# A change to a kernel

A Trainium2 kernel in raw Bass. Each change is traced through the code before it is run; then its result is given, and at the end why.

## The inputs

From the reference program:

~~~python
D_MODEL = 1024
BATCH = 1
SEQ = 512
DEPTH = 2
HEAD_DIM = 64
EPS = 1e-6
N_BRANCH = 3
CONV_WIDTH = D_MODEL
CONV_KERNEL = 31
RET_HEADS = 4
RET_QK_DIM = D_MODEL // RET_HEADS
RET_V_DIM = 2 * RET_QK_DIM
RET_CHUNK = 128
RET_THETA = 10000.0
ATTN_HEADS = D_MODEL // HEAD_DIM
ATTN_KV_HEADS = 4
ATTN_WINDOW = 128
ATTN_BLOCK = 128
ROPE_THETA = 500000.0
ROPE_DIM = HEAD_DIM // 4
IN_SPLITS = (
    2 * CONV_WIDTH,
    CONV_WIDTH,
    RET_HEADS * RET_QK_DIM,
    RET_HEADS * RET_QK_DIM,
    RET_HEADS * RET_V_DIM,
    RET_HEADS * RET_V_DIM,
    ATTN_HEADS * HEAD_DIM,
    ATTN_KV_HEADS * HEAD_DIM,
    ATTN_KV_HEADS * HEAD_DIM,
    ATTN_HEADS * HEAD_DIM,
    N_BRANCH * D_MODEL,
)
IN_WIDTH = sum(IN_SPLITS)
DEPTH_2 = 1
CHUNK = 64
GM_BLOCK = 128
GM_GROUP_DIM = 128
GM_WIDTH = D_MODEL
GM_GROUPS = GM_WIDTH // GM_GROUP_DIM
HG_DK = 128
HG_DV = 128
HG_HEADS = D_MODEL // 128
HG_KWIDTH = HG_HEADS * HG_DK
HG_WIDTH = HG_HEADS * HG_DV
HG_CHUNK = 16
def setup_inputs(seed=0):
    out = dict(first_inputs(seed))
    for name, value in second_inputs(seed + 1).items():
        if name != "x":
            out[name + "_2"] = value
    return out
def setup_inputs(seed=0):
    import zlib
    import numpy as np
    out = dict(_drawn_inputs(seed))
    spreads = {}
    factors = {'conv_b': 3.066,
     'conv_ln_g': 5.144,
     'conv_ln_b': 5.909,
     'q_norm_g': 8.0,
     'k_norm_g': 8.0,
     'attn_sink': 8.0}
    for name, (base, spread) in spreads.items():
        noise = np.random.default_rng([zlib.crc32(name.encode()), seed]).standard_normal(out[name].shape)
        drawn = base * np.exp(spread * noise) if base else spread * noise
        out[name] = __import__('jax').numpy.asarray(drawn.astype(out[name].dtype))
    for name, factor in factors.items():
        out[name] = (out[name] * factor).astype(out[name].dtype)
    return out
~~~

## The kernel

This version passes the check below. Parts that the changes do not touch are left out, as marked.

~~~python
import concourse.bass as bass
from concourse import mybir
from contextlib import ExitStack
P = 128
T = 512
PRIMED = 1
D = 1024
NT = D // P
DEPTH = 2
TAPS = 31
PAD = TAPS // 2
PARTNER = [r + 8 if r < 8 else r - 8 if r < 16 else r for r in range(32)]
# ... lines 13 to 26 left out
ALPHA = 2.0 ** 0.25
# ... lines 28 to 32 left out
    (0, 0), (4, 4), (6, 6), (18, 21), (22, 26), (25, 35), (29, 39), (31, 41), (35, 45), (37, 47))
BLOCK_G = DEPTH * LAYER_GROUPS
BLOCK_U = DEPTH * LAYER_USES + 1
HG, GM_V, HG_OUT, GM_U, GM_OUT, MIX_OUT, PLE = (0, 8, 10, 14, 16, 20, 22)
N_SLABS = 4 * BLOCK_G + 4 * 22 + 2 + 8 + 2 * 22 + 8 * 3
N_PLAIN = 4 * (BLOCK_G + PLE) + 10
# ... lines 39 to 55 stand in the diff
    return 5 * p + 1 + n
def load_of(p, up):
    return 2 * p + up + 8 * (p // 8)
def load_out(g, i):
    return 2 * min(8 * g + 8, PAIRS) + 8 * g + i
LOADS = 2 * PAIRS + 8 * len(FF_GROUPS)
# ... lines 62 to 73 left out
U_SIZE = 14208
U_A, U_B, U_C, U_VT, U_SG, U_T, U_VF, U_DT = 0, 2048, 4096, 6144, 8192, 10240, 12288, 13312
def build(nc, ins, out, xsave):
    f32, f32r, i16, i32 = mybir.dt.float32, mybir.dt.float32r, mybir.dt.int16, mybir.dt.int32
    A = mybir.ActivationFunctionType
    O = mybir.AluOpType
    AX = mybir.AxisListType.X
    ctx = ExitStack()
    with ctx:
        def sb(name, shape, dt=f32):
            return ctx.enter_context(nc.sbuf_tensor(name, shape, dt))
        raw = sb("raw", [P, 2, NT * P])
        whi = sb("whi", [P, 4, NT * P], f32r)
        wlo = sb("wlo", [P, 4, NT * P], f32r)
        hhi = sb("hhi", [P, NT, T], f32r)
        hlo = sb("hlo", [P, NT, T], f32r)
        z_plain = nc.alloc_sbuf_tensor_at("z_plain", [P, 2, NT * T], f32, offset=nc.sbuf_base - 8 * NT * T)
        zhi = sb("zhi", [P, NT, T], f32r)
# ... lines 92 to 98 stand in the diff
        ones_r = sb("ones_r", [P, P], f32r)
        ones = sb("ones", [P, P])
        blk64 = sb("blk64", [P, P])
        blk64_r = sb("blk64_r", [P, P], f32r)
        vec = sb("vec", [P, NVEC])
        vec2 = sb("vec2", [P, NVEC2])
# ... lines 105 to 109 left out
        U = sb("U", [P, U_SIZE])
        Ur = nc.alloc_sbuf_tensor_at("Ur", [P, U_SIZE], f32r, offset=nc.sbuf_base - 4 * U_SIZE)
        gem = ctx.enter_context(nc.psum_tensor("gem", [P, 4, T], f32))
        xp = ctx.enter_context(nc.psum_tensor("xp", [P, 4, T], f32))
        H = ((hhi, hlo), (zhi, zlo), (zhi, zlo))
        Z = ((zhi, zlo), (hhi, hlo), (hhi, hlo))
# ... lines 116 to 124 left out
        QK, OT, ST, SG, TT, VF = (tiles(U_A, 4), tiles(U_B, 4), tiles(U_C, 4), tiles(U_SG, 4),
                                  tiles(U_T, 4), tiles(U_VF, 2))
        VT = tiles(U_VT, 4)
        VHI, VLO = (Ur[:, a:a + 4 * T].rearrange("p (a b) -> p a b", a=4) for a in (U_A, U_C))
        SUMS = tuple(Ur[:, a:a + T] for a in (U_VF, U_VF + T))
        DT = U[:, U_DT:U_DT + 896]
# ... lines 131 to 138 left out
        PB = [[U[:, U_T:U_T + T], U[:, U_T + T:U_T + 2 * T]],
# ... lines 140 to 150 left out
        KE, QD, VFH, SMK = (U[:, n * T:(n + 1) * T] for n in (8, 9, 10, 13))
        KT, VTK = tiles(11 * T, 4, P), tiles(12 * T, 4, P)
        KES, QDS = (dict(zip(SEGMENTS, [first] + [U[:, n * T:(n + 1) * T] for n in rest]))
                    for first, rest in ((KE, (14, 16, 18)), (QD, (15, 17, 19))))
        SS = tiles(20 * T, 3, P)
        at, DEC, KF, QF = 21 * T, {}, {}, {}
        for w in SEGMENTS:
            DEC[w], KF[w], QF[w] = (U[:, a:a + T // w] for a in range(at, at + 3 * T // w, T // w))
            at += 3 * T // w
        OH, OSQ, HT = (U[:, n * T:(n + 1) * T] for n in (22, 23, 24))
        VG = XC = tiles(0, 8)
        MG2 = PL = tiles(U_C, 8)
        SGB = tiles(U_SG, 4)
        GW = U[:, U_SG + 1024:U_SG + 2048].rearrange("p (a b) -> p a b", a=NT)
# ... lines 165 to 183 stand in the diff
        def raw_of(p, m):
# ... lines 185 to 193 stand in the diff
        NEGLG, NSK, DW = sm[:, 0:8], sm[:, 8:24], sm[:, 24:56]
        EPS, EPS5, ONE = sm[:, 56:57], sm[:, 57:58], sm[:, 58:59]
        MX, DEN = sm[:, 59:63], sm[:, 63:67]
        NM, RSUM, ES = ([sm[:, c:c + 4], sm[:, c + 4:c + 8]] for c in (67, 83, 91))
        REC = [sm[:, c:c + 4] for c in (99, 103, 107)]
        VS, VM = sm[:, 67:71], sm[:, 71:75]
        EPS64 = rsq[:, 64:65]
        LB, OML, NBF, LBT = lbs[:, 0:8], lbs[:, 8:16], lbs[:, 16:24], lbs[:, 24:40]
        def key_parts(L, pr):
            return tuple(t[:, 6 + pr, :] for t in Z[L])
        def query_parts(L, p):
            return tuple(t[:, (p + 4) % 6, :] for t in Z[L])
# ... lines 206 to 209 left out
        def sem(name):
            return ctx.enter_context(nc.semaphore(name))
        raw_in = [sem(f"raw_in{i}") for i in range(2)]
        hi_done, lo_done, slab_done = sem("hi_done"), sem("lo_done"), sem("slab_done")
        evac = [sem(f"evac{b}") for b in range(4)]
        const_in, x_in, x_out, tab_in, vec_in = (sem(n) for n in ("const_in", "x_in", "x_out", "tab_in", "vec_in"))
        x_first = [sem(f"x_first{i}") for i in range(4)]
        gm_in, gb_in, p_in, out_done = (sem(n) for n in ("gm_in", "gb_in", "p_in", "out_done"))
        consts, passed = sem("consts"), sem("passed")
        sq_ready, sq_added, sq_sum, ssq, rstd = (sem(n) for n in ("sq_ready", "sq_added", "sq_sum", "ssq", "rstd"))
        ln_part, ln_mean, ln_cent, ln_rest, ln_off, ln_dsq, ln_var, ln_mul, ln_hi, ln_out = (sem(n) for n in (
            "ln_part", "ln_mean", "ln_cent", "ln_rest", "ln_off", "ln_dsq", "ln_var", "ln_mul", "ln_hi", "ln_out"))
        ds_ready, far_ready = sem("ds_ready"), sem("far_ready")
        e_in, e_hi, e_ready, e_done, e_out, e_back = (sem(n) for n in (
            "e_in", "e_hi", "e_ready", "e_done", "e_out", "e_back"))
        h_ready, z_ready = sem("h_ready"), sem("z_ready")
        rs_ready, scaled, yr_clear = sem("rs_ready"), sem("scaled"), sem("yr_clear")
        p_hi, n_made, n_hi = sem("p_hi"), sem("n_made"), sem("n_hi")
        layer_done, out_ready, p_done = sem("layer_done"), sem("out_ready"), sem("p_done")
        lg_ready, dt_arg, dt_ready, roped = sem("lg_ready"), sem("dt_arg"), sem("dt_ready"), sem("roped")
        v_done, v_sums, v_ready, score_done, st_ready = (sem(n) for n in (
            "v_done", "v_sums", "v_ready", "score_done", "st_ready"))
        qk_high, qk_ready, v_mean, v_high, st_mul, st_high = (sem(n) for n in (
            "qk_high", "qk_ready", "v_mean", "v_high", "st_mul", "st_high"))
        vt_done, vt_ready = sem("vt_done"), sem("vt_ready")
        pv_done, o_ready, conv_done = sem("pv_done"), sem("o_ready"), sem("conv_done")
        osq, ossq, ovar, orstd = (sem(n) for n in ("osq", "ossq", "ovar", "orstd"))
        k_high, k_ready, x_high, x_ready = sem("k_high"), sem("k_ready"), sem("x_high"), sem("x_ready")
        a_sq, a_low, a_ssq, a_rs, a_kn, a_rope = (sem(n) for n in (
            "a_sq", "a_low", "a_ssq", "a_rs", "a_kn", "a_rope"))
        s_done, m_ready, p_exp, r_ready, p_ready0, p_ready1 = (sem(n) for n in (
            "s_done", "m_ready", "p_exp", "r_ready", "p_ready0", "p_ready1"))
        t_done, t_ready, ao_done, ao_read, th_ready = (sem(n) for n in (
            "t_done", "t_ready", "ao_done", "ao_read", "th_ready"))
        csum, cmean, cssq, cvar, crstd, cn, cs = (sem(n) for n in (
            "csum", "cmean", "cssq", "cvar", "crstd", "cn", "cs"))
        lb_arg, lb_exp, lb_ready = (sem(n) for n in ("lb_arg", "lb_exp", "lb_ready"))
        f_ready, lf_ready, scan_done, gap_ready, eb_ready, gap_exp, ke_ready, qd_ready = (sem(n) for n in (
            "f_ready", "lf_ready", "scan_done", "gap_ready", "eb_ready", "gap_exp", "ke_ready", "qd_ready"))
        klev_ready, lev_ready = sem("klev_ready"), sem("lev_ready")
        hg_t, hg_tr, hg_sc, hg_sel, hg_p, hg_up, hg_inter = (sem(n) for n in (
            "hg_t", "hg_tr", "hg_sc", "hg_sel", "hg_p", "hg_up", "hg_inter"))
        hg_osq, hg_var, hg_rstd = sem("hg_osq"), sem("hg_var"), sem("hg_rstd")
        ones_ready = sem("ones_ready")
        merged_in, merged_hi = sem("merged_in"), sem("merged_hi")
        vn_ready, vn_t, vnt_ready, gm_done, gm_read = (sem(n) for n in (
            "vn_ready", "vn_t", "vnt_ready", "gm_done", "gm_read"))
        sg_used = sem("sg_used")
# ... lines 258 to 263 stand in the diff
        block = ctx.enter_context(nc.Block())
        def apart(eng):
            eng.sem_inc(passed, 1)
        @block.sync
        def _(sp):
            W = ins["slabs"]
            sp.dma_start(raw[:, 0, :], W[0]).then_inc(raw_in[0], 16)
            for i in range(4):
                sp.dma_start(XN[:, 2 * i:2 * i + 2, :], ins["x"][:, 2 * i:2 * i + 2, :]).then_inc(x_first[i], 16)
            sp.dma_start(raw[:, 1, :], W[1]).then_inc(raw_in[1], 16)
            with sp.Fori(1, N_PLAIN // 2) as g:
                for s in range(2):
                    sp.wait_ge(lo_done, g * 2 + (s - 1))
                    sp.dma_start(raw[:, s, :], W[g * 2 + s]).then_inc(raw_in[s], 16)
            def load(q):
                sp.dma_start(RAWS[PLACE[q]], W[N_PLAIN + q]).then_inc(f_in[PLACE[q]], 16)
            def release_pair(p, up):
                sp.wait_ge(f_lo, pool_low(p, A22 if up else A12))
                sp.wait_ge(f_sum, 4 * p + 4)
            def release_out(g, i):
                sp.wait_ge(f_lo, pool_out(g, i, 1))
            for g, n in enumerate(FF_GROUPS):
                for i in range(n):
                    p = STARTS[g] + i
                    for up in range(2):
                        if p == 0:
                            sp.wait_ge(lo_done, N_PLAIN - 1 + up)
                        elif p == 1:
                            sp.wait_ge(h_ready, 16 * DEPTH + 18)
                        elif i < 2:
                            release_out(g - 1, 4 + 2 * i + up)
                        else:
                            release_pair(p - 2, up)
                        load(load_of(p, up))
# ... lines 298 to 305 left out
            for n, i in enumerate(LAST_ORDER):
                sp.wait_ge(out_ready, n + 1)
                sp.dma_start(out[i], yr[:, i, :]).then_inc(out_done, 16)
            sp.wait_ge(out_done, 16 * NT)
            sp.wait_ge(x_out, 16 * (DEPTH - 1))
        @block.gpsimd
        def _(pool):
# ... lines 313 to 317 left out
            pool.memset(cv[:, :, 0:PAD], 0.0).then_inc(consts, 1)
            pool.memset(cv[:, :, PAD + T:VW], 0.0).then_inc(consts, 1)
            def low(G, k):
                pool.wait_ge(hi_done, G * 4 + (k + 1))
                for h in range(2):
                    c = slice(h * NT * P // 2, (h + 1) * NT * P // 2)
                    part = pool.tensor_tensor(wlo[:, k % 4, c], raw[:, k % 2, c], whi[:, k % 4, c].bitcast(f32),
                                              O.subtract)
                part.then_inc(lo_done, 1)
            def probabilities(L, t):
                c = t % 3
                pool.wait_ge(r_ready, L * 16 + t // 3 * 2 + c)
                for hf in range(2):
                    last = pool.tensor_scalar(PB[c][hf], PB[c][hf], REC[c][:, hf:hf + 1], None, O.mult)
                last.then_inc(p_ready1, 1)
# ... lines 333 to 342 left out
            at = 0
            for L in range(DEPTH):
# ... lines 345 to 347 left out
                if L:
                    pool.wait_ge(z_ready, L * 40 + PRIMED)
                for h in range(2):
                    pool.memset(yr[:, 4 * h:4 * h + 4, :], 0.0).then_inc(yr_clear, 1)
                    low((clear + h) // 4, (clear + h) % 4)
                lows(clear + 2, first)
                for p in range(9):
                    if p:
                        probabilities(L, 3 * p - 1)
                    if p < 8:
                        low((first + p) // 4, (first + p) % 4)
                        probabilities(L, 3 * p + 1)
                at = first + 8
            lows(at, N_PLAIN)
# ... lines 362 to 374 stand in the diff
        @block.tensor
        def _(pe):
            pe.sem_inc(slab_done, 1)
            pe.wait_ge(consts, 1)
            pe.wait_ge(ones_ready, 1)
            (hhi, hlo), (zhi, zlo) = H[DEPTH], Z[DEPTH]
            def gemm(G, k, outs, first=None):
                pe.wait_ge(lo_done, G * 4 + (k + 1))
                for bank, uses, terms in outs:
                    pe.wait_ge(evac[bank], uses + PRIMED)
                    for n, (r, hi, lo) in enumerate(terms):
                        if first is not None:
                            pe.wait_ge(first[0], first[1] + (n + 1))
                        wh = whi[:, k % 4, r * P:(r + 1) * P]
# ... lines 389 to 420 left out
            def square_sum(n, bank):
                pe.wait_ge(sq_sum, n + 1)
                if n in WHOLE_SUMS:
                    pe.matmul(xp[:, bank, :], ones_r[:, :], SUMS[0], start=True, stop=False)
                    pe.matmul(xp[:, bank, :], ones_r[:, :], SUMS[1], start=False, stop=True).then_inc(ssq, 1)
# ... lines 426 to 428 left out
                pe.matmul(xp[:, bank, :], ones[:, :], TT[:, 1, :], start=False, stop=True).then_inc(ssq, 1)
# ... lines 430 to 443 left out
            def layer(L):
# ... lines 445 to 562 left out
                def a_norm(n):
# ... lines 564 to 570 left out
                    for tb in range(4):
                        at = (n - 2) * 8 + 2 * tb
# ... lines 573 to 591 left out
                def rows(k, a, b):
                    bank, use = (k, u) if k < 4 else (3, u + (k - 3))
# ... lines 594 to 641 left out
                def a_pv(p):
# ... lines 643 to 646 left out
                    for c in range(3):
                        for n, cols in spans(c):
                            lo, hi = max(n - 1, 0), min(n + 2, 4)
                            for j in range(lo, hi):
                                at = cols.start + (j - lo) * P
# ... lines 652 to 859 left out
            Gp, up = BLOCK_G + PLE, BLOCK_U + PLE - 1
            shifted_sums(2, XC[:, 7, :])
            for k in range(2):
                pe.wait_ge(lo_done, Gp * 4 + (k + 1))
                pe.wait_ge(h_ready, 16 * DEPTH + 10)
                for j in range(2):
                    b = (2 * k + j + 2) % 4
                    pe.wait_ge(evac[b], up + 1 + PRIMED)
# ... lines 868 to 874 left out
            abreast(Gp, range(2, 5), up + 2, 16 * DEPTH + 10, k0=2)
            for k in range(5, 10):
                hslab(Gp, k, up + 2, k0=2)
            def pair_product(p, m, o, hi, lo, opens=False):
                j = unit(p, m)
                if m in BY_POOL:
                    pe.wait_ge(f_lo, pool_low(p, m))
                else:
                    pe.wait_ge(f_own, own_low(p, m))
                for r in range(4):
                    wh, wl = (half_slot(w, j)[:, r * P:(r + 1) * P] for w in (whi, wlo))
                    pe.matmul(o, wh, hi[:, r, :], start=(opens and r == 0), stop=False, skip_group_check=True)
                    pe.matmul(o, wh, lo[:, r, :], start=False, stop=False, skip_group_check=True)
# ... lines 888 to 918 stand in the diff
                    for r in range(4 * h, min(4 * h + 4, n)):
                        if i == 0:
                            pe.wait_ge(z_ready, Z0 + 24 + STARTS[g] + r + 1 + PRIMED)
                        wh, wl = (half_slot(w, j)[:, (r - 4 * h) * P:(r - 4 * h + 1) * P] for w in (whi, wlo))
                        pe.matmul(o, wh, zhi[:, r, :], start=(r == 0), stop=False)
                        pe.matmul(o, wh, zlo[:, r, :], start=False, stop=False)
                        mm = pe.matmul(o, wl, zhi[:, r, :], start=False, stop=(r == n - 1))
                    mm.then_inc(f_free, 1)
            for g, n in enumerate(FF_GROUPS):
                for p in range(STARTS[g], STARTS[g] + n):
# ... lines 929 to 935 left out
        def _(act):
# ... lines 937 to 940 left out
            def high(G, k, free=True):
# ... lines 942 to 944 left out
                act.activation(whi[:, k % 4, :], raw[:, k % 2, :], A.Copy).then_inc(hi_done, 1)
# ... lines 946 to 948 left out
            def read(k, dst, func, bias=0.0, scale=1.0, bank=None):
                b = k % 4 if bank is None else bank
                act.activation(dst, gem[:, b, :], func, bias=bias, scale=scale).then_inc(evac[b], 1)
# ... lines 952 to 964 left out
            def shifted_root(n):
                act.wait_ge(ln_off, (0, None, 1, 2)[n] + 1)
                act.activation(DSQ, xp[:, 1, :], A.Square, scale=1.0 / D).then_inc(ln_dsq, 1)
                if n == 3:
                    act.activation(DS, xp[:, 1, :], A.Copy, scale=-1.0 / D).then_inc(ds_ready, 1)
# ... lines 970 to 1004 left out
            def layer(L):
                g0, u0 = L * LAYER_GROUPS, L * LAYER_USES
                zhi, zlo = Z[L]
# ... lines 1008 to 1189 left out
                def exps(t):
# ... lines 1191 to 1199 left out
                    for hf in range(2):
                        head, x = C_SINK + t // 12 * 8 + t // 3 % 4 + 4 * hf, slice(hf * k, hf * k + k)
                        last = act.activation(ES[i][:, x], NM[i][:, x], A.Exp, bias=vec[:, head:head + 1])
# ... lines 1203 to 1438 left out
            for i in range(NT):
# ... lines 1440 to 1442 left out
                act.activation(VNT[:, i % 2, :], xp[:, i % 2, :], A.Copy).then_inc(vnt_ready, 1)
# ... lines 1444 to 1452 left out
            for i in range(7):
                act.activation(H[DEPTH][0][:, i, :], MG2[:, i, :], A.Copy).then_inc(merged_hi, 1)
            tick(G, 3)
            act.wait_ge(z_ready, DEPTH * 40 + 16 + PRIMED)
            act.dma_start(GW2, ins["p"]).then_inc(p_in, 16)
            log_exp()
            for i in range(NT):
                high(BLOCK_G + MIX_OUT + i // 4, i % 4 + 3)
                if i == 2:
                    act.wait_ge(z_ready, DEPTH * 40 + 24 + PRIMED)
# ... lines 1463 to 1465 left out
            Gp, up = BLOCK_G + PLE, BLOCK_U + PLE - 1
# ... lines 1467 to 1489 left out
            act.preload_act_table(A.Sigmoid)
            def high_half(j, src, arrived):
                if j >= 8:
                    act.wait_ge(f_free, j - 7)
                else:
                    act.wait_ge(slab_done, N_PLAIN - 4 + j // 2 + 1 + PRIMED)
# ... lines 1496 to 1524 stand in the diff
                elif at < 7 * n + 16:
                    high_out(g, (at - 7 * n) // 2, (at - 7 * n) % 2)
                elif g < 2:
                    high_pair(STARTS[g + 1] + (at - 7 * n - 16) // 7, (at - 7 * n - 16) % 7)
            high_pair(1, A11)
# ... lines 1530 to 1563 stand in the diff
                    for h in range(2):
                        ahead(g, n, 7 * n + 2 * i + h + 8)
                    if g == 2:
                        for j in LN_TURNS[i]:
                            centered(3, j, cv[:, j, 0:T])
            shifted_root(3)
            for n, i in enumerate(LAST_ORDER):
                act.wait_ge(ln_mul, 16 + n + 1)
                ln_whole(i, cv[:, i, 0:T], B_LN2, out_ready)
        @block.vector
        def _(dve):
            tt, ts, stt = dve.tensor_tensor, dve.tensor_scalar, dve.scalar_tensor_tensor
            dve.sem_inc(z_ready, 1)
            dve.sem_inc(ke_ready, 1)
            dve.sem_inc(qd_ready, 1)
            dve.sem_inc(sg_used, 1)
# ... lines 1580 to 1582 left out
            def split(hi, lo, src, count):
                dve.tensor_copy(hi, src)
                dve.drain()
                tt(lo, src, hi.bitcast(f32), O.subtract).then_inc(count, 1)
            def ln_bank(n, i):
                return (2 + i if n == 3 else i) % 4
            def add_square(n, i):
                dve.drain()
                dve.wait_ge(sq_ready, 8 * n + i + 1)
                added = tt(TT[:, 2, :], TT[:, 2, :], TT[:, i % 2, :], O.add)
                if i < 6:
                    added.then_inc(sq_added, 1)
                elif n not in WHOLE_SUMS:
                    added.then_inc(sq_sum, 1)
# ... lines 1597 to 1599 left out
            def ln_tiles(n, src, make, off):
                def lessened(x, by):
                    return stt(x, xp[:, 0, :], -4.0 / (D * by), x, O.mult, O.add)
                def made(i):
                    make(i).then_inc(ln_cent, 1)
                    dve.drain().then_inc(evac[ln_bank(n, i)], 1)
                for i in range(3):
                    make(i).then_inc(evac[ln_bank(n, i)], 1)
                    dve.drain()
                    if i == 1:
                        tt(TT[:, 3, :], src(0), src(1), O.add)
                        dve.drain()
                        split(*mean_parts(n), TT[:, 3, :], ln_part)
                    if n == 0 and i == 2:
                        dve.wait_ge(e_hi, 1)
                        tt(hlo[:, 3:7, :], MG[:, 0:4, :], hhi[:, 3:7, :].bitcast(f32), O.subtract).then_inc(e_ready, 1)
                dve.wait_ge(ln_mean, n + 1)
                for i in range(3):
                    lessened(src(i), 1.0).then_inc(ln_cent, 1)
                lessened(*off(3))
                dve.drain()
                for i in range(3, 7):
                    made(i)
                    first = src(2) if i == 3 else TT[:, 3, :]
                    rest = tt(TT[:, 3, :], first, src(i), O.add)
                    if i == 6:
                        rest.then_inc(ln_rest, 1)
                    lessened(*off(i + 1))
                    for j in ((1,), (2, 3), (4,), (5, 6))[i - 3]:
                        add_square(DEPTH + n, j)
                    dve.drain()
                made(7)
# ... lines 1632 to 1679 left out
            def layer(L):
# ... lines 1681 to 1793 left out
                def mask_scores(hd):
                    dve.wait_ge(dt_ready, L * 4 + hd + 1)
                    for a in range(2):
                        for j in range(2 * a, 2 * a + 2):
                            dve.wait_ge(score_done, L * 16 + hd * 4 + (j + 1))
                            o = xp[:, 2 + j % 2, :]
                            last = tt(o, o, DT[:, 384 - j * P:896 - j * P], O.mult)
# ... lines 1801 to 1822 left out
                def value_lows(hd):
                    for tb in range(4):
                        dve.wait_ge(v_high, L * 16 + hd * 4 + (tb + 1))
                        last = stt(VLO[:, tb, :], VT[:, tb, :], VM[:, tb:tb + 1], VHI[:, tb, :].bitcast(f32),
# ... lines 1827 to 1831 left out
                def gated(hd):
                    dve.drain()
                    dve.wait_ge(orstd, L * 4 + hd + 1)
                    for v in range(0, 4, 2):
                        for w in (v, v + 1):
                            tt(OT[:, w, :], OT[:, w, :], RS, O.mult)
                        dve.drain()
                        for w in (v, v + 1):
                            dve.tensor_copy(zhi[:, w, :], OT[:, w, :])
                        dve.drain()
                        for w in (v, v + 1):
                            tt(zlo[:, w, :], OT[:, w, :], zhi[:, w, :].bitcast(f32), O.subtract).then_inc(z_ready, 1)
# ... lines 1844 to 1952 left out
                def per_head(tile, p, k):
                    at = p // 4 * 8 + p % 4
# ... lines 1955 to 1975 left out
                def normalise(t):
# ... lines 1977 to 1986 left out
                    for hf in range(2):
                        for b, (n, cols) in enumerate(spans(0)):
                            x = PB[0][hf][:, cols]
                            last = ts(x, x, REC[0][:, hf * 2 + b:hf * 2 + b + 1], None, O.mult)
                    last.then_inc(p_ready0, 1)
                def gate(p):
                    dve.wait_ge(th_ready, L * 8 + (p + 1))
                    stt(SG[:, p % 2, :], TH, 1.0, gem[:, 3, :], O.add, O.mult).then_inc(evac[3], 1)
# ... lines 1995 to 2028 left out
                def sum8(get, acc):
                    tt(acc, get(0), get(1), O.add)
                    for i in range(2, NT):
                        dve.drain()
                        last = tt(acc, acc, get(i), O.add)
# ... lines 2034 to 2140 left out
            def el_scan(hd):
# ... lines 2142 to 2144 left out
                last = chunks(BC)[:, :, CHUNK16 - 1:CHUNK16].to_broadcast([P, T // CHUNK16, CHUNK16])
# ... lines 2146 to 2157 left out
            def k_levels():
                dve.tensor_copy(DEC[16], chunks(EB)[:, :, CHUNK16 - 1])
                dve.drain()
                for w in (16, 32, 64):
# ... lines 2162 to 2165 left out
                    last = longer(KES[2 * w], KES[w], KF[w])
                last.then_inc(klev_ready, 1)
            def el_q(hd):
                dve.wait_ge(evac[2], BU + 1 + hd + PRIMED)
                tt(QD, QS, EB, O.mult).then_inc(qd_ready, 1)
                for w in (16, 32, 64):
                    dve.drain()
                    last = longer(QDS[2 * w], QDS[w], QF[w])
# ... lines 2174 to 2192 left out
            def update(p):
# ... lines 2194 to 2196 left out
                for tb in (1, 2):
                    last = stt(SS[:, tb, :], SS[:, tb - 1, :], DEC[P][:, tb:tb + 1], xp[:, 2, tb * P:(tb + 1) * P],
# ... lines 2199 to 2247 left out
            for i in range(NT):
                stt(VG[:, i, :], xp[:, 0, :], -1.0 / D, VG[:, i, :], O.mult, O.add).then_inc(ln_cent, 1)
# ... lines 2250 to 2257 left out
            for i in range(NT):
# ... lines 2259 to 2261 left out
                ts(v, v, col(B_GM, i), col(B_GM + NT, i), O.mult, O.add).then_inc(vn_ready, 1)
# ... lines 2263 to 2279 left out
            for i in range(7):
                dve.wait_ge(merged_hi, i + 1)
                tt(hlo[:, i, :], MG2[:, i, :], hhi[:, i, :].bitcast(f32), O.subtract).then_inc(z_ready, 1)
# ... lines 2283 to 2285 left out
            for i in range(2):
                split(zhi[:, i, :], zlo[:, i, :], GW2[:, i, :], h_ready)
            def mixed(i):
                product(BLOCK_G + MIX_OUT + i // 4, i % 4)
                return stt(XC[:, i, :], yr[:, i, :], ALPHA, gem[:, i % 4, :], O.mult, O.add)
            ln_tiles(2, lambda i: XC[:, i, :], mixed, lambda i: (yr[:, i, :], ALPHA))
            Gp, up = BLOCK_G + PLE, BLOCK_U + PLE - 1
            ln_root(2, lambda i: XC[:, i, :])
            ln_halves(2, lambda i: XC[:, i, :], B_LN1)
            def lessen(n, x, y):
                return tt(DIFF[n], x, y, O.subtract)
            first, second = (slice(n * HALF, (n + 1) * HALF) for n in range(2))
# ... lines 2298 to 2331 stand in the diff
            for k in range(2, 10):
# ... lines 2333 to 2399 stand in the diff
    k, n = m.shape
    return m.reshape(k // P, P, n // P, P).transpose(2, 1, 0, 3)
def kernel(**inputs):
    import numpy as np
    import concourse.bacc as bacc
    from concourse.bass_utils import run_bass_kernel_spmd
# ... lines 2406 to 2477 left out
    at = 0
# ... lines 2479 to 2508 left out
    ca, sa = angles(500000.0, 8)
# ... lines 2510 to 2545 left out
~~~

## The check

Each version is built for the chip and then run in the instruction-level simulator with its race detector on. The run must end, and the outputs must be finite and agree with the reference within bounds. A version can fail by a data race, a semaphore race, a deadlock, NaN or inf, wrong values, a read of memory that it has not written, or a refusal by the build. The simulator fills memory that was never written with NaN and refuses most reads of bytes that still belong to an earlier tile.

## Change 1, to the kernel above

~~~diff
--- before.py
+++ after.py
@@ -39,17 +39,25 @@
 PAIRS = sum(FF_GROUPS)
 STARTS = (0, 8, 16)
 A11, A12, S1, A22, S2, S4, S3 = range(7)
-BY_POOL = (A11, A12, A22, S2, S4)
+BY_POOL = (A11, A12, A22)
+SUMMED = (S1, S3, S2, S4)
+BY_DVE = (S1, S2, S4, S3)
 def unit(p, m):
     return 7 * p + 16 * (p // 8) + m
 def unit_out(g, i, h):
     return 7 * min(8 * g + 8, PAIRS) + 16 * g + 2 * i + h
 def pool_low(p, m):
-    return 5 * p + 16 * (p // 8) + BY_POOL.index(m) + 1
+    return 3 * p + 16 * (p // 8) + BY_POOL.index(m) + 1
 def pool_out(g, i, h):
-    return 5 * min(8 * g + 8, PAIRS) + 16 * g + 2 * i + h + 1
+    return 3 * min(8 * g + 8, PAIRS) + 16 * g + 2 * i + h + 1
 def own_low(p, m):
-    return 2 * p + (1 if m == S1 else 2)
+    return 4 * p + BY_DVE.index(m) + 1
+def summed(p, m):
+    return 4 * p + SUMMED.index(m) + 1
+def is_last(p):
+    return p % 8 == 7 or p == PAIRS - 1
+def made_before(p):
+    return p - p // 8
 def added(p, n):
     return 3 * p + 1 + n
 def kept(p, n):
@@ -92,7 +100,6 @@
         zlo = sb("zlo", [P, NT, T], f32r)
         cv = sb("cv", [P, NT, VW])
         yr = sb("yr", [P, NT, T])
-        yr_r = nc.alloc_sbuf_tensor_at("yr_r", [P, NT * T], f32r, offset=nc.sbuf_base - 4 * NT * T)
         tab = sb("tab", [P, 2, T])
         amask = sb("amask", [P, 3 * P])
         ident = sb("ident", [P, P])
@@ -165,19 +172,13 @@
         GB = U[:, U_T + 1024:U_T + 2048].rearrange("p (a b) -> p a b", a=NT)
         VNT = tiles(U_VF, 2)
         RAWS = (raw[:, 0, :], raw[:, 1, :], U[:, U_T + 2 * T:U_T + 4 * T], U[:, U_VF:U_VF + 2 * T])
-        flat_tab = tab[:, :, :].rearrange("p a b -> p (a b)")
-        SUM = ((flat_tab[:, 0:T], flat_tab[:, T:2 * T], U[:, U_C:U_C + T], U[:, U_C + T:U_C + 2 * T]),
-               tuple(U[:, U_C + n * T:U_C + (n + 1) * T] for n in range(2, 6)))
         HALF = T // 2
-        KEPT5, KEPT2 = ([U[:, U_C + (6 + e) * T + n * HALF:U_C + (6 + e) * T + (n + 1) * HALF] for e in range(2)]
-                        for n in range(2))
-        GATE = [U[:, U_SG + (2 + e) * T:U_SG + (3 + e) * T] for e in range(2)]
+        GATE, UP, PROD = ([yr[:, 2 * n + e, :] for e in range(2)] for n in range(3))
+        KEPT5, KEPT2 = ([yr[:, n, e * HALF:(e + 1) * HALF] for e in range(2)] for n in (6, 7))
         def quads(t):
             return t.rearrange("p (a b) -> p a b", a=4)
         DIFF = [quads(z_plain[:, n, at:at + 2 * T]) for n, at in ((0, 4 * T), (1, 4 * T), (1, 6 * T), (0, 6 * T))]
-        DIFF_HI, DIFF_LO = ([quads(t) for t in (
-            Ur[:, at:at + 2 * T], yr_r[:, at:at + 2 * T],
-            yr_r[:, 4 * T + at:6 * T + at], Ur[:, 4 * T + at:6 * T + at])] for at in (0, 2 * T))
+        DIFF_HI, DIFF_LO = ([quads(Ur[:, a + at:a + at + 2 * T]) for a in (U_A, U_C, U_VT, U_B)] for at in (0, 2 * T))
         def half_slot(t, j):
             n = (4 + j) % 8
             return t[:, n // 2, n % 2 * T:(n % 2 + 1) * T]
@@ -185,9 +186,9 @@
             t = RAWS[PLACE[load_of(p, 1 if m == A22 else 0)]]
             return t[:, 0:T] if m == A11 else t[:, T:2 * T]
         def sum_of(p, m):
-            return SUM[p % 2][(S1, S2, S4, S3).index(m)]
+            return gem[:, (2 + SUMMED.index(m)) % 4, :]
         def source(p, m):
-            return sum_of(p, m) if m in (S1, S2, S4, S3) else raw_of(p, m)
+            return sum_of(p, m) if m in SUMMED else raw_of(p, m)
         def raw_out(g, i, h):
             return RAWS[PLACE[load_out(g, i)]][:, h * T:(h + 1) * T]
         GW2 = tiles(U_SG + 1024, 2)
@@ -258,6 +259,7 @@
         f_in = [raw_in[0], raw_in[1], sem("f_in2"), sem("f_in3")]
         f_sum, f_hi, f_lo, f_own, f_free = (sem(n) for n in ("f_sum", "f_hi", "f_lo", "f_own", "f_free"))
         f_diff, f_dhi, f_added, f_kept = sem("f_diff"), sem("f_dhi"), sem("f_added"), sem("f_kept")
+        f_prod, f_zhi = sem("f_prod"), sem("f_zhi")
         def loaded(eng, q):
             b = PLACE[q]
             eng.wait_ge(f_in[b], 16 * (NTH[q] + 1 + (N_PLAIN // 2 if b < 2 else 0)))
@@ -362,13 +364,32 @@
             def low_half(j, src):
                 pool.wait_ge(f_hi, j + 1)
                 pool.tensor_tensor(half_slot(wlo, j), src, half_slot(whi, j).bitcast(f32), O.subtract).then_inc(f_lo, 1)
+            def gated(p):
+                pool.wait_ge(f_added, added(p, 2))
+                pool.wait_ge(f_kept, kept(p, 4))
+                pool.tensor_tensor(PROD[p % 2], UP[p % 2], SGB[:, p % 2, :], O.mult).then_inc(f_prod, 1)
+            def rounded(p):
+                pool.wait_ge(f_zhi, made_before(p) + 1)
+                pool.tensor_tensor(Z[DEPTH][1][:, p % 8, :], PROD[p % 2], Z[DEPTH][0][:, p % 8, :].bitcast(f32),
+                                   O.subtract)\
+                    .then_inc(z_ready, 1)
             for g, n in enumerate(FF_GROUPS):
-                for p in range(STARTS[g], STARTS[g] + n):
-                    for m in BY_POOL:
-                        low_half(unit(p, m), source(p, m))
+                first, last = STARTS[g], STARTS[g] + n - 1
+                for p in range(first, last + 1):
+                    low_half(unit(p, A11), source(p, A11))
+                    if p >= first + 2:
+                        gated(p - 2)
+                    low_half(unit(p, A12), source(p, A12))
+                    low_half(unit(p, A22), source(p, A22))
+                    if p >= first + 2:
+                        rounded(p - 2)
                 for i in range(NT):
                     for h in range(2):
                         low_half(unit_out(g, i, h), raw_out(g, i, h))
+                        if (i, h) == (0, 0):
+                            gated(last - 1)
+                        if (i, h) == (1, 1):
+                            rounded(last - 1)
             pool.wait_ge(ds_ready, 1)
             for i in LAST_ORDER[3:]:
                 pool.tensor_tensor(cv[:, i, 0:T], cv[:, i, 0:T], DS, O.add).then_inc(far_ready, 1)
@@ -888,31 +909,46 @@
                     mm = pe.matmul(o, wl, hi[:, r, :], start=False, stop=(r == 3), skip_group_check=True)
                 mm.then_inc(f_free, 1)
             def pair(p):
-                g, x, y = p // 8, 2 * (p % 2), 2 * (p % 2) + 1
-                ca, cb, cc, cd = xp[:, x, 0:HALF], gem[:, x, 0:HALF], xp[:, y, 0:HALF], gem[:, y, 0:HALF]
+                e, first = p % 2, p % 8 == 0
+                a, b, c = xp[:, e, 0:HALF], xp[:, 2, 0:HALF], xp[:, 3, 0:HALF]
                 t1, t2 = slice(0, HALF), slice(HALF, T)
+                def emptied(i):
+                    if p >= 8 and p % 8 < 2:
+                        pe.wait_ge(evac[(2 + i) % 4], up + 4 + 2 * (p // 8) + PRIMED)
                 if p >= 2:
                     pe.wait_ge(f_added, added(p - 2, 2))
-                pair_product(p, A11, ca, hhi[:, 0:4, t1], hlo[:, 0:4, t1], True)
-                if p % 8 < 2:
-                    pe.wait_ge(evac[x], up + 4 + 2 * g + PRIMED)
-                pair_product(p, A12, cb, hhi[:, 4:8, t1], hlo[:, 4:8, t1], True)
+                emptied(7 if e else 4)
+                pair_product(p, A11, a, hhi[:, 0:4, t1], hlo[:, 0:4, t1], True)
+                if p:
+                    pe.wait_ge(f_kept, kept(p - 1, 2))
+                emptied(5)
+                pair_product(p, A12, b, hhi[:, 4:8, t1], hlo[:, 4:8, t1], True)
+                if p:
+                    pe.wait_ge(f_added, added(p - 1, 1))
+                else:
+                    pe.wait_ge(f_diff, 2)
+                emptied(6)
+                pair_product(p, S1, c, DIFF_HI[0], DIFF_LO[0], True)
+                pe.wait_ge(f_kept, kept(p, 0))
                 if p == 0:
-                    pe.wait_ge(f_diff, 9)
-                pair_product(p, S1, cc, DIFF_HI[0], DIFF_LO[0], True)
-                if p % 8 < 2:
-                    pe.wait_ge(evac[y], up + 4 + 2 * g + PRIMED)
-                pair_product(p, A22, cd, DIFF_HI[3], DIFF_LO[3], True)
+                    pe.wait_ge(f_diff, 3)
+                pair_product(p, A22, b, DIFF_HI[3], DIFF_LO[3], True)
                 pe.wait_ge(f_added, added(p, 0))
-                pair_product(p, S2, ca, DIFF_HI[1], DIFF_LO[1])
+                if p == 0:
+                    pe.wait_ge(f_diff, 4)
+                pair_product(p, S2, a, DIFF_HI[1], DIFF_LO[1])
                 pe.wait_ge(f_kept, kept(p, 1))
-                pair_product(p, S4, cc, hhi[:, 4:8, t2], hlo[:, 4:8, t2])
+                pair_product(p, S4, c, hhi[:, 4:8, t2], hlo[:, 4:8, t2])
                 pe.wait_ge(f_kept, kept(p, 3))
-                pair_product(p, S3, ca, DIFF_HI[2], DIFF_LO[2])
+                if p == 0:
+                    pe.wait_ge(f_diff, 5)
+                pair_product(p, S3, a, DIFF_HI[2], DIFF_LO[2])
             def down(g, n, i):
                 bank = (2 + i) % 4
-                o = gem[:, bank, :]
+                o = gem[:, bank, :] if g == 2 else xp[:, (0, 2, 3, 1)[i % 4], :]
                 pe.wait_ge(evac[bank], up + 4 + 2 * g + i // 4 + PRIMED)
+                if i == 0:
+                    pe.wait_ge(f_added, added(STARTS[g] + n - 2, 2))
                 for h in range(2):
                     j = unit_out(g, i, h)
                     pe.wait_ge(f_lo, pool_out(g, i, h))
@@ -1496,29 +1532,39 @@
                 arrived()
                 act.activation(half_slot(whi, j), src, A.Copy).then_inc(f_hi, 1)
             def high_pair(p, m):
-                if m in (S1, S2, S4, S3):
+                if m in SUMMED:
                     high_half(unit(p, m), source(p, m),
-                              lambda: act.wait_ge(f_sum, 4 * p + (S1, S2, S4, S3).index(m) + 1))
+                              lambda: act.wait_ge(f_sum, summed(p, m)))
                 else:
                     high_half(unit(p, m), source(p, m), lambda: loaded(act, load_of(p, 1 if m == A22 else 0)))
             def high_out(g, i, h):
                 high_half(unit_out(g, i, h), raw_out(g, i, h), lambda: loaded(act, load_out(g, i)))
             def diff_high(n):
-                act.wait_ge(f_diff, 5)
+                act.wait_ge(f_diff, 1)
                 act.activation(DIFF_HI[n], DIFF[n], A.Copy).then_inc(f_dhi, 1)
             for k in range(2, 10):
                 if 2 < k < 7:
                     high(Gp, k + 3)
-                if k >= 7:
-                    high_pair(0, 2 * (k - 7))
-                    high_pair(0, 2 * (k - 7) + 1)
+                if k == 7:
+                    high_pair(0, A11)
+                    high_pair(0, A12)
+                if k == 8:
+                    high_pair(0, S1)
+                    high_pair(0, A22)
+                if k == 9:
+                    high_pair(0, S2)
                 act.wait_ge(slab_done, Gp * 4 + (k + 1) + PRIMED)
                 act.wait_ge(sg_used, max(k - 2 - 3, 0) + PRIMED)
                 read(k, SGB[:, k % 4, :], A.Sigmoid, bias=col(B_PLE, k - 2))
-                if 4 <= k < 8:
-                    diff_high((0, 3, 1, 2)[k - 4])
+                if 4 <= k < 7:
+                    if k == 6:
+                        act.wait_ge(sg_used, 4 + PRIMED)
+                    diff_high((0, 3, 1)[k - 4])
+            act.preload_act_table(A.Silu)
+            high_pair(0, S4)
+            act.wait_ge(sg_used, 8 + PRIMED)
+            diff_high(2)
             high_pair(0, S3)
-            act.preload_act_table(A.Silu)
             def ahead(g, n, at):
                 if at < 7 * n:
                     high_pair(STARTS[g] + at // 7, at % 7)
@@ -1530,34 +1576,33 @@
             for g, n in enumerate(FF_GROUPS):
                 for p in range(STARTS[g], STARTS[g] + n):
                     e = p % 2
-                    x, y = xp[:, 2 * e, :], xp[:, 2 * e + 1, :]
+                    a, b, c = xp[:, e, 0:HALF], xp[:, 2, 0:HALF], xp[:, 3, 0:HALF]
                     for m in range(7):
                         if m == A12:
                             act.wait_ge(f_free, unit(p, A12) + 1)
-                            if p < 2:
-                                act.wait_ge(sg_used, 8 + PRIMED)
-                            act.activation(GATE[e][:, 0:HALF], gem[:, 2 * e, 0:HALF], A.Copy).then_inc(f_kept, 1)
+                            if p == 0:
+                                act.wait_ge(f_sum, summed(0, S4))
+                            act.activation(GATE[e][:, 0:HALF], b, A.Copy).then_inc(f_kept, 1)
                         if m == S1:
                             act.wait_ge(f_free, unit(p, S1) + 1)
                             if p >= 2:
                                 act.wait_ge(f_added, added(p - 2, 2))
-                            act.activation(KEPT5[e], y[:, 0:HALF], A.Copy).then_inc(f_kept, 1)
+                            act.activation(KEPT5[e], c, A.Copy).then_inc(f_kept, 1)
                         if m == A22:
                             act.wait_ge(f_free, unit(p, A22) + 1)
-                            if p == 0:
-                                act.wait_ge(f_sum, 4)
-                            else:
-                                act.wait_ge(z_ready, DEPTH * 40 + 24 + p + PRIMED)
-                            act.activation(TT[:, 0, 0:HALF], gem[:, 2 * e + 1, 0:HALF], A.Copy).then_inc(f_kept, 1)
+                            if p >= 2:
+                                act.wait_ge(z_ready, DEPTH * 40 + 24 + p - 1 + PRIMED)
+                            act.activation(UP[e][:, 0:HALF], b, A.Copy).then_inc(f_kept, 1)
                         if m == S2:
                             act.wait_ge(f_free, unit(p, S2) + 1)
-                            act.activation(KEPT2[e], x[:, 0:HALF], A.Copy).then_inc(f_kept, 1)
+                            act.activation(KEPT2[e], a, A.Copy).then_inc(f_kept, 1)
                         if m == S3:
                             act.wait_ge(f_added, added(p, 1))
-                            if p >= 2:
-                                act.wait_ge(z_ready, DEPTH * 40 + 24 + p - 1 + PRIMED)
                             act.activation(SGB[:, e, :], GATE[e], A.Silu).then_inc(f_kept, 1)
                         ahead(g, n, 7 * (p - STARTS[g]) + m + 8)
+                        if m == A22 and p > STARTS[g]:
+                            act.wait_ge(f_prod, made_before(p - 1) + 1)
+                            act.activation(Z[DEPTH][0][:, (p - 1) % 8, :], PROD[(p - 1) % 2], A.Copy).then_inc(f_zhi, 1)
                 if g == 2:
                     log_exp()
                 for i in range(NT):
@@ -2298,34 +2343,32 @@
             lessen(0, yr[:, 0:4, second], yr[:, 0:4, first])
             lessen(2, yr[:, 4:8, second], yr[:, 0:4, second])
             dve.drain()
-            lessen(1, yr[:, 4:8, second], DIFF[0]).then_inc(f_diff, 1)
+            lessen(1, yr[:, 4:8, second], DIFF[0])
             dve.drain()
             lessen(3, yr[:, 4:8, first], DIFF[1]).then_inc(f_diff, 1)
-            for i in range(0, NT, 4):
-                ts(cv[:, i:i + 4, 0:T], yr[:, i:i + 4, :], ALPHA, None, O.mult)
-            dve.drain().then_inc(f_diff, 3)
-            def sums(p, ms):
+            def add(p, *ms):
                 a, b = (RAWS[PLACE[load_of(p, n)]] for n in range(2))
                 for m in ms:
+                    s = sum_of(p, m)
                     if m == S1:
                         for n in range(2):
                             loaded(dve, load_of(p, n))
-                        if p >= 2:
-                            dve.wait_ge(f_lo, pool_low(p - 2, S4))
-                        op = tt(sum_of(p, S1), b[:, 0:T], b[:, T:2 * T], O.add)
+                        dve.drain()
+                        op = tt(s, b[:, 0:T], b[:, T:2 * T], O.add)
+                    elif m == S3:
+                        op = tt(s, a[:, 0:T], b[:, 0:T], O.subtract)
                     elif m == S2:
                         dve.drain()
-                        op = tt(sum_of(p, S2), sum_of(p, S1), a[:, 0:T], O.subtract)
-                    elif m == S4:
+                        op = tt(s, sum_of(p, S1), a[:, 0:T], O.subtract)
+                    else:
                         dve.drain()
-                        op = tt(sum_of(p, S4), a[:, T:2 * T], sum_of(p, S2), O.subtract)
-                    else:
-                        op = tt(sum_of(p, S3), a[:, 0:T], b[:, 0:T], O.subtract)
+                        op = tt(s, a[:, T:2 * T], sum_of(p, S2), O.subtract)
                     op.then_inc(f_sum, 1)
-            def low_half(p, m):
-                j = unit(p, m)
-                dve.wait_ge(f_hi, j + 1)
-                tt(half_slot(wlo, j), sum_of(p, m), half_slot(whi, j).bitcast(f32), O.subtract).then_inc(f_own, 1)
+            def low(p, *ms):
+                for m in ms:
+                    j = unit(p, m)
+                    dve.wait_ge(f_hi, j + 1)
+                    tt(half_slot(wlo, j), sum_of(p, m), half_slot(whi, j).bitcast(f32), O.subtract).then_inc(f_own, 1)
             def diff_low(at, n):
                 dve.wait_ge(f_dhi, at + 1)
                 tt(DIFF_LO[n], DIFF[n], DIFF_HI[n].bitcast(f32), O.subtract).then_inc(f_diff, 1)
@@ -2333,67 +2376,79 @@
                 i = k - 2
                 if i == 0:
                     dve.wait_ge(e_back, 16)
+                if k == 9:
+                    low(0, S1)
                 dve.wait_ge(evac[k % 4], up + 3 + (k - 2) // 4 + PRIMED)
                 tt(TT[:, k % 2, :], SGB[:, k % 4, :], PL[:, i, :], O.mult).then_inc(sg_used, 1)
                 dve.drain()
-                tt(cv[:, i, 0:T], cv[:, i, 0:T], TT[:, k % 2, :], O.add)
-                dve.drain()
-                if 4 <= k < 8:
-                    diff_low(k - 4, (0, 3, 1, 2)[k - 4])
+                stt(cv[:, i, 0:T], yr[:, i, :], ALPHA, TT[:, k % 2, :], O.mult, O.add)
+                if k in (5, 6):
+                    diff_low(k - 5, (0, 3)[k - 5])
                 if k == 7:
-                    sums(0, (S1, S2, S4, S3))
+                    diff_low(2, 1)
+                    add(0, S1, S3)
                 if k == 8:
-                    low_half(0, S1)
-            sums(1, (S1, S2, S4, S3))
-            low_half(0, S3)
+                    add(0, S2)
+            add(0, S4)
+            low(0, S2)
+            diff_low(3, 2)
+            low(0, S4, S3)
+            add(1, S1, S3)
             def early(p):
-                e = p % 2
-                x = xp[:, 2 * e, :]
                 dve.wait_ge(f_kept, kept(p, 0))
-                tt(GATE[e][:, first], x[:, first], GATE[e][:, first], O.add).then_inc(f_added, 1)
-            def late(p, following):
-                e = p % 2
-                x, y = xp[:, 2 * e, :], xp[:, 2 * e + 1, :]
+                tt(GATE[p % 2][:, first], xp[:, p % 2, first], GATE[p % 2][:, first], O.add).then_inc(f_added, 1)
+            def gate(p):
                 dve.wait_ge(f_free, unit(p, S4) + 1)
                 dve.wait_ge(f_kept, kept(p, 3))
-                tt(GATE[e][:, second], KEPT2[e], y[:, first], O.add).then_inc(f_added, 1)
+                tt(GATE[p % 2][:, second], xp[:, 3, first], KEPT2[p % 2], O.add).then_inc(f_added, 1)
+            def ups(p):
+                e = p % 2
                 dve.wait_ge(f_free, unit(p, S3) + 1)
-                tt(TT[:, 0, first], x[:, first], TT[:, 0, first], O.add)
-                tt(TT[:, 0, second], x[:, first], KEPT5[e], O.add).then_inc(f_added, 1)
-                if following:
-                    low_half(p + 1, S3)
-                dve.drain()
-                dve.wait_ge(f_kept, kept(p, 4))
-                tt(TT[:, 1, :], TT[:, 0, :], SGB[:, e, :], O.mult)
-                dve.drain()
-                split(zhi[:, p % 8, :], zlo[:, p % 8, :], TT[:, 1, :], z_ready)
-                dve.drain()
+                tt(UP[e][:, first], xp[:, e, first], UP[e][:, first], O.add)
+                tt(UP[e][:, second], xp[:, e, first], KEPT5[e], O.add).then_inc(f_added, 1)
             for g, n in enumerate(FF_GROUPS):
                 last = STARTS[g] + n - 1
                 for p in range(STARTS[g], last + 1):
+                    if p > STARTS[g]:
+                        ups(p - 1)
+                        if p < last:
+                            add(p + 1, S1, S3)
                     early(p)
-                    if p + 2 <= last:
-                        sums(p + 2, (S1, S2))
-                    if p + 1 <= last:
-                        low_half(p + 1, S1)
-                    if p + 2 <= last:
-                        sums(p + 2, (S4, S3))
-                    late(p, p + 1 <= last)
-                def added(i):
+                    if p < last:
+                        add(p + 1, S2)
+                        low(p + 1, S1)
+                        add(p + 1, S4)
+                        low(p + 1, S2, S4)
+                    gate(p)
+                    if p < last:
+                        low(p + 1, S3)
+                ups(last)
+                dve.drain()
+                dve.wait_ge(f_kept, kept(last, 4))
+                tt(TT[:, 1, :], UP[last % 2], SGB[:, last % 2, :], O.mult)
+                dve.drain()
+                dve.wait_ge(z_ready, DEPTH * 40 + 24 + last + PRIMED)
+                split(zhi[:, last % 8, :], zlo[:, last % 8, :], TT[:, 1, :], z_ready)
+                dve.drain()
+                def added_out(i):
                     dve.wait_ge(f_free, unit_out(g, i, 1) + 1)
                     y = cv[:, i, 0:T]
-                    return tt(y, gem[:, (2 + i) % 4, :], y, O.add)
+                    return tt(y, gem[:, (2 + i) % 4, :] if g == 2 else xp[:, (0, 2, 3, 1)[i % 4], :], y, O.add)
                 if g < 2:
                     for i in range(NT):
-                        added(i).then_inc(evac[(2 + i) % 4], 1)
-                        if i in (3, 5):
-                            sums(last + 1 + (i - 3) // 2, (S1, S2, S4, S3))
+                        added_out(i).then_inc(evac[(2 + i) % 4], 1)
+                        if i == 3:
+                            add(last + 1, S1, S3)
+                        if i == 4:
+                            add(last + 1, S2, S4)
+                        if i == 5:
+                            low(last + 1, S1)
                         if i == 6:
-                            low_half(last + 1, S1)
-                    low_half(last + 1, S3)
-                    dve.drain()
+                            low(last + 1, S2, S4)
+                    low(last + 1, S3)
+                    add(last + 2, S1, S3)
                 else:
-                    ln_tiles(3, lambda i: cv[:, i, 0:T], added, lambda i: (cv[:, i, 0:T], 1.0))
+                    ln_tiles(3, lambda i: cv[:, i, 0:T], added_out, lambda i: (cv[:, i, 0:T], 1.0))
             ln_root(3, lambda i: cv[:, i, 0:T])
             ln_last(lambda i: cv[:, i, 0:T], B_LN2)
 def _matmul_layout(m, cols=None):
~~~

### Trace

1. Hunks in order.
- Constants: `BY_POOL` keeps A11, A12, A22. `SUMMED` orders sums S1, S3, S2, S4; `BY_DVE` orders lows S1, S2, S4, S3.
- Buffers: `yr_r` and the SBUF sums go. GATE/UP/PROD/KEPT move into `yr`, DIFF_HI/LO into U, sums into `gem`.
- Semaphores `f_prod`, `f_zhi` are new.
- Pool gains `gated` and `rounded`, which increment `f_prod` and `z_ready` respectively.
- PE: `pair` uses xp[e], xp[2], xp[3]; `down` uses xp for g<2.
- ACT: new order of highs and diffs, and the zhi copy.
- DVE: new `add`, `low`, `ups`, `gate` order.

2. Counts. The pool makes 3 lows per pair and 16 per output group; `pool_low` and `pool_out` use 3 and 16. DVE makes 4 sums, in order 1, 2, 3, 4 = S1, S3, S2, S4, which is `summed`. The sync wait `4 * p + 4` still means all four sums. DVE lows run S1, S2, S4, S3 everywhere: at the start `low(0, S1)`, `low(0, S2)`, `low(0, S4, S3)`. These match `own_low`.

3. Operand legality. `add` for S2 has one PSUM input, `sum_of(p, S1)`, and one SBUF input, with fp32 output in PSUM. S4 is the same. The pool's new operands (UP, PROD, SGB, z) are SBUF, and its remaining sources are RAWS. Legal.

4. Does DIFF_HI/LO overwrite live PL? PL is U 4096..8191. DIFF 0 and 3 lie in U 0..4095, over the old XC, and `f_diff` 1 follows XC's DVE use. DIFF_HI[1] covers PL 0-1 and waits for `sg_used` 4+1, so tiles 0..3 are consumed. LO[1] covers PL 2-3 and comes at k=7. DIFF_HI[2] covers PL 4-5 after `sg_used` 9; LO[2] follows it. Closed. `f_diff` becomes 1, then 2, 3, 4, 5 for parts 0, 3, 1, 2; PE waits 2 (S1), 3 (A22), 4 (S2), 5 (S3).

5. First sums against PLE banks. Reads k=6, 7, 8, 9 use gem 2, 3, 0, 1. DVE writes S1/S3 to gem 2/3 after waiting for read 7, S2 to gem 0 after read 8, and S4 to gem 1 after read 9. ACT reads S1 at k=8 before read 8, so DVE's S2 subtraction follows it. Closed.

6. Startup progress. ACT k=8 needs `f_sum` 1, made after read 7. ACT k=9 needs `f_sum` 3, made after read 8. DVE's `low(0, S1)` needs `f_hi` 3, made at ACT k=8. S4 needs `f_sum` 4, after k=9. DVE's `diff_low(2, 1)` needs ACT's k=6 copy, which needs `sg_used` 5, made at DVE k=5. No cycle.

7. yr reuse. `stt(cv..., yr[:, i, :], ALPHA...)` is yr's last old reader. ACT's first GATE copy waits for `summed(0, S4)` = 4; `add(0, S4)` starts with `dve.drain()` after the k=9 stt. UP and KEPT writes follow on ACT. Closed.

8. Middle pair p=3 (unit 21). ACT's `ahead` at m=0..6 makes highs of p=4 for A12, S1, A22, S2, S4, S3, then A11 of p=5. DVE runs ups(2), add(4,S1,S3), early(3), add(4,S2), low(4,S1), add(4,S4), low(4,S2,S4), gate(3), low(4,S3). High S2(4) needs A22(3) free; S4 needs S2(3), whose `added(3,0)` comes from early; S3 needs S4(3). ACT then waits for `added(3,1)` from gate. No wait turns back.

9. Pool against ACT. At p=3, m=A22, ACT waits for `f_prod` 3, from gated(2). That needs ups(2), Silu(2) and A11(5)? The pool loop issues gated(p-2) at p=4, so the low needed is A11(4), whose high came at p=2, m=6. Correction: only A11(4) is needed. rounded(1), which precedes it, needs zhi(1), copied during p=2. At last p=7, gated(6) follows output low (0,0), whose high came at p=6, m=6. rounded(6) follows (1,1), whose high came at p=7, m=2. Open.

10. `z_ready` order. Pool makes tiles 0..6; DVE waits for 24 + 7 + PRIMED over the base before making tile 7, so increments are ordered. `made_before(8)` = 7, matching seven pool products in group 0. The z tile 0 rewrite at p=9 follows PE's group 0 outputs through `f_free`.

11. Reuse of UP and SGB. At p>=2 ACT waits at A22 for tiles through p-2. Tile p-2 implies its UP and SGB were read, so Silu at S3 is covered too. PROD[p%2] is rewritten after rounded(p-2), which waited for ACT's copy. KEPT5 and KEPT2 wait on `added(p-2, 2)`.

12. xp banks. A12(p) waits for `kept(p-1, 2)`, A22(p) for `kept(p, 0)`. S1(p) waits for `added(p-1, 1)`, after gate read xp[3]. A11(p) waits for `added(p-2, 2)`. S2, S4, S3 wait for early, KEPT5 and KEPT2. Output 0 takes xp[0] after `added(last-1, 2)`; other outputs follow z tile 7, after ups(last). At p=8, 9 the calls emptied(4), (7), (5), (6) name evac 2, 1, 3, 0, for xp 0, 1, 2, 3, with count up+6: two releases past up+4. Group 2 returns to gem, its sums having been lowered before PE used them.

13. Group change. `add(8, S1, S3)` at i=3 needs output slots 4 and 5 released, reachable after early outputs. low S1 at i=5 needs `f_free` 67, output (5,0); S2/S4 at i=6 need 69 and 70; S3 needs 71 after i=7. All are met.

14. Sum banks in the steady loop. `add(p+1, S1)` overwrites gem 2 after DVE's low(p, S1), which waited for ACT's high. Banks 0, 1, 3 behave alike. One overlap remains: after `kept(p, 0)` ACT reads gem 2 for high S1(p+1) while DVE reads gem 2 for S2(p+1). Nothing orders these two reads; S4 with gem 0 is similar. The bytes are not changed, so a data race proper is absent. The Trainium skill's PSUM page counts read against read on a bank as a collision, so a detector modelling it would object.

15. Weighing. Counts, reuse and progress close in all traced places. The riskiest new access is DVE's read of gem 2 beside ACT's read; `f_hi` and the next low close every write against it, but not the read pair. A pass is forecast, with a PSUM bank conflict as the main alternative.

Verdict before the run: it passes the check (chance of passing: 66 in 100).

### Result

The version failed with a data race.

~~~text
PsumBankConflict: PSUM bank conflict (core 0): DVE READ(gem) and the earlier Activation READ(gem) both use PSUM bank 2, partitions 0-31, and nothing orders them: the earlier instruction is Activation instruction #1518 and engine DVE is only synchronized with Activation instructions through #1517.
Prior Instruction I-16794 : ACT Activation wait:S[f_sum]>=5 out=[dt.float32r@whi_set+2560:[[4096, 128], [1, 512]]] in=[dt.float32@gem_set+1024:[[2048, 128], [1, 512]], 0, 1, 0] func=ActivationFunctionType.Copy  update:S[f_hi]++1
Current Instruction I-22265 : DVE TensorTensor out=[dt.float32@gem_set:[[2048, 128], [1, 512]]] in=[dt.float32@gem_set+1024:[[2048, 128], [1, 512]], dt.float32@U_set+11264:[[14208, 128], [1, 512]]] op=AluOpType.subtract  update:S[f_sum]++1
~~~

## Trying a fix

Step 14 found it. `S[f_sum]>=5` is high S1(1); DVE's subtract into bank 0 is `add(1, S2)`. `low` already waits for `f_hi`, so each low must precede the sum that rereads its bank, at the group change too.

~~~diff
--- before.py
+++ after.py
@@ -2416,8 +2416,9 @@
                     early(p)
                     if p < last:
+                        low(p + 1, S1)
                         add(p + 1, S2)
-                        low(p + 1, S1)
+                        low(p + 1, S2)
                         add(p + 1, S4)
-                        low(p + 1, S2, S4)
+                        low(p + 1, S4)
                     gate(p)
                     if p < last:
@@ -2440,11 +2441,11 @@
                         if i == 3:
                             add(last + 1, S1, S3)
-                        if i == 4:
-                            add(last + 1, S2, S4)
                         if i == 5:
                             low(last + 1, S1)
+                            add(last + 1, S2)
                         if i == 6:
-                            low(last + 1, S2, S4)
-                    low(last + 1, S3)
+                            low(last + 1, S2)
+                            add(last + 1, S4)
+                    low(last + 1, S4, S3)
                     add(last + 2, S1, S3)
                 else:
~~~

Each low's `f_hi` wait puts ACT's read before DVE's next read of that bank. `f_sum` and `f_own` keep their orders. High S2(p+1) needs only A22(p) free, so no wait turns back; at the group change, highs S1 and S2 need `f_free` 67 and 69, met at i=5 and i=6. The startup sums already follow reads 8 and 9. A hidden second fault in `xp`, `yr` or the left-out lines is the main risk. Chance of passing: 76 in 100.

The patched version passed the check.

The run confirms that the new order builds, ends and agrees with the reference; the patched version was not run on a chip. It cures the fault, at the group change too, though no run tested that hunk alone. It gives up the overlap of ACT's high copy of S1 with DVE's sum S2, and of the high copy of S2 with the sum S4. "must precede" is too strong: a wait on `f_hi` alone would order the reads. "needs only A22(p) free" omits the S2 sum, which ACT awaits through `f_sum`.

## Why change 1 failed

The deciding rule stands in the message and in the Trainium skill's PSUM page: two engines that access one bank and quadrant at the same time collide, reads included, so a wait must keep them apart. Before the change the sums lay in SBUF, where ACT and DVE could read one sum together.

That page measured ScalarE-read with VectorE-read raising the error and mostly returning wrong data, so on a chip the run could end with that error and wrong values whenever the two reads overlap. This kernel on a chip: not run.

The trace in hindsight. Step 14 found the exact pair: "ACT reads gem 2 for high S1(p+1) while DVE reads gem 2 for S2(p+1). Nothing orders these two reads". It also named the S2/S4 pair in bank 0, which the patched version orders as well. The error is its dismissal, "a data race proper is absent", repeated in step 15 as a residual risk. It assumed that unchanged bytes excuse two readers and that the detector might not model banks. With the rule in hand, `early(p)` followed by `add(p + 1, S2)`, with no wait on `f_hi` between, was decisive before the run.

Step 9 ends "Open." and is never closed. It does close: rounded(6) needs the zhi copy that ACT makes in pair 7 at m = A22. That copy waits for gated(6), issued after output low (0,0), whose high came in pair 6. The startup order in step 5 holds.

To carry over. When a change moves an intermediate from SBUF into PSUM, check every pair of accesses by two engines to the same bank and 32-partition quadrant, two reads included, for a wait or a chain of waits that orders them. Once such a pair is found unordered, it is the failure, even though no byte changes.
